# A change to a kernel

A Trainium2 kernel in raw Bass. Each change is traced through the code before it is run; then its result is given, and at the end why.

## The inputs

From the reference program:

~~~python
D_MODEL = 1024
BATCH = 1
SEQ = 512
DEPTH = 1
NSA_HEADS = 8
NSA_GROUPS = 2
HEADS_PER_GROUP = NSA_HEADS // NSA_GROUPS
HEAD_DIM = 64
NSA_WIDTH = NSA_HEADS * HEAD_DIM
KV_WIDTH = NSA_GROUPS * HEAD_DIM
CMP_BLOCK = 32
CMP_STRIDE = 16
CMP_HIDDEN = 256
SEL_BLOCK = 64
SEL_TOPK = 16
WINDOW = 512
Q_BLOCK = 64
ROPE_THETA = 10000.0
FORCED_SCORE = 1.0e4
NEG = -1.0e30
S5_WIDTH = D_MODEL // 2
S5_GROUP = 16
S5_GROUPS = S5_WIDTH // S5_GROUP
S5_STATE = 64
DT_MIN = 1.0e-3
DT_MAX = 1.0e-1
N_BRANCHES = 2
RMS_EPS = 1.0e-6
D_IN = NSA_WIDTH + 6 * KV_WIDTH + 3 * NSA_HEADS + NSA_WIDTH + 2 * S5_WIDTH + N_BRANCHES * D_MODEL
kernel_name = "hybrid_nsa_s5_gated_block"
~~~

The reference program's inputs, by name, type and shape:

~~~text
x: float32 [1, 512, 1024]
norm_g: float32 [1, 1024]
w_in: float32 [1, 1024, 4888]
cmp_pos_k: float32 [1, 32, 64]
cmp_pos_v: float32 [1, 32, 64]
cmp_w1_k: float32 [1, 2048, 256]
cmp_w2_k: float32 [1, 256, 64]
cmp_w1_v: float32 [1, 2048, 256]
cmp_w2_v: float32 [1, 256, 64]
s5_lam_re: float32 [1, 32, 64]
s5_lam_im: float32 [1, 32, 64]
s5_log_dt: float32 [1, 32]
s5_b_re: float32 [1, 32, 64, 16]
s5_b_im: float32 [1, 32, 64, 16]
s5_c_re: float32 [1, 32, 16, 64]
s5_c_im: float32 [1, 32, 16, 64]
s5_d: float32 [1, 512]
w_glu: float32 [1, 512, 512]
b_glu: float32 [1, 512]
w_proj_nsa: float32 [1, 512, 1024]
w_proj_s5: float32 [1, 512, 1024]
w_out: float32 [1, 1024, 1024]
final_g: float32 [1024]
~~~

## The kernel

This version passes the check below. Parts that the changes do not touch are left out, as marked.

~~~python
from contextlib import ExitStack
import concourse.bass as bass
from concourse import mybir
F32 = mybir.dt.float32
F32R = mybir.dt.float32r
ALU = mybir.AluOpType
ACT = mybir.ActivationFunctionType
AX_X = mybir.AxisListType.X
P = 128
T, D = 512, 1024
NT = T // P
KT = D // P
HEADS, GROUPS, DH = 8, 2, 64
HPG = HEADS // GROUPS
NC = 32
S5W = 512
SG, SC, SN = 32, 16, 64
CH = 4
NCH = T // CH
RUN, NRUN = 8, NCH // 8
RUN2 = 4
GP = SG // 2
# ... lines 23 to 28 left out
COL = dict(q=0, kc=512, vc=640, ksl=768, vsl=896, kwi=1024, vwi=1152, gl=1280, gn=1304, u=1816, gs=2328,
           mga=2840, mgb=3864)
VAL_N = 2 * P + 3 * HEADS
NRAW, NSPLIT = 3, 2
# ... lines 33 to 41 stand in the diff
    b += [(f"wo{q}_{h}", 1) for q in range(4) for h in range(2)]
    return b
F_LOW_AFTER = ["gn2", "glu1", "gn3", "pb0"]
# ... lines 45 to 57 left out
def fill_pieces():
    at = {}
    for job, (s0, s1) in FILL.items():
        n = 4 if job[:3] == "glu" else KT
        cuts = [n * k // (s1 - s0 + 1) for k in range(s1 - s0 + 2)]
# ... lines 63 to 68 stand in the diff
    uses, reads, jobs = [0] * 8, [0] * 8, {}
    def use(job, bank, nreads=1, nfills=1):
        before = reads[bank]
        uses[bank] += nfills
        reads[bank] += nreads
        jobs[job] = (bank, before, uses[bank], reads[bank])
    ring = [0]
    def pj(job, nreads=1, banks=tuple(range(8))):
# ... lines 77 to 82 left out
    use("B", 2, 4)
    for r in range(2):
        use(f"CT{r}", 3 + r, 3)
# ... lines 86 to 94 stand in the diff
    use("kc", 0, 8)
    use("TT0", 2)
# ... lines 97 to 117 stand in the diff
        w = s - LAG
        if s < NS:
            for g in range(GROUPS):
# ... lines 121 to 126 left out
        for job in FILL:
# ... lines 128 to 138 left out
def build_program(nc, a, out):
# ... lines 140 to 151 left out
    J = bank_plan()
    ctx = ExitStack()
    with ctx:
        def sb(name, shape, dt=F32):
            return ctx.enter_context(nc.sbuf_tensor(name, shape, dt))
        def shared(name, size, *sets):
            made = {}
            for tensors in sets:
                with ExitStack() as once:
                    for n, shape, dt in tensors:
                        made[n] = once.enter_context(nc.sbuf_tensor(n, shape, dt))
            sb(name, [P, size])
            return made
        hT_hi = sb("hT_hi", [P, KT, T], F32R)
        hT_lo = sb("hT_lo", [P, KT, T], F32R)
        raw = sb("raw", [P, NRAW, BLK])
# ... lines 168 to 174 left out
        qr = sb("qr", [P, HPG, T])
        m = shared("room_q", 2048, [("qn", [P, HPG, T], F32)], [("tmp", [P, 4, T], F32)])
        qn, tmp = m["qn"], m["tmp"]
        sg_nsa = tmp[:, 2:4, :]
        m = shared("room_k", 1024, [("bb", [P, 2, GP, SC], F32)], [("kr", [P, 2, T], F32)], [("gfin", [P, D], F32)])
        bb, kr, gfin = m["bb"], m["kr"], m["gfin"]
        m = shared("room_v", 1024, [("c_nat", [P, 2, 4, SN], F32)],
                   [("v_tok", [P, NT, 2, P], F32)])
        c_nat, v_tok = m["c_nat"], m["v_tok"]
        m = shared("room_flat", 2048,
                   [("flat_k", [P, 16, GROUPS, NC], F32), ("flat_v", [P, 16, GROUPS, NC], F32)],
# ... lines 186 to 196 stand in the diff
                   [("prob", [P, 4, GROUPS, T], F32)],
                   [("m_hi", [P, KT, T], F32R)])
        b_rows, E, WT, prob, m_hi = m["b_rows"], (m["E_re"], m["E_nim"]), m["WT"], m["prob"], m["m_hi"]
# ... lines 200 to 203 left out
        X, z_hi, z_lo, m_lo = m["X"], m["z_hi"], m["z_lo"], m["m_lo"]
        m = shared("room_4", 4096,
                   [("rows", [P, 7, P], F32), ("dt_in", [P, 2], F32)],
                   [("TT", [P, GP, CH, SC], F32)],
                   [("yT", [P, 4, T], F32)],
# ... lines 209 to 218 stand in the diff
        m = shared("room_6", 512, [("CS", [P, SG, SC], F32)], [("v_blk", [P, GROUPS, HPG * DH], F32)])
        CS, v_blk = m["CS"], m["v_blk"]
        causal = sb("causal", [P, T])
        ident = sb("ident", [P, P])
        CT = sb("CT", [P, 2, GP, SC])
# ... lines 224 to 229 left out
        hid = sb("hid", [P, 2, 2, GROUPS * NC])
# ... lines 231 to 244 left out
        bank = [ctx.enter_context(nc.psum_tensor(f"bank{i}", [P, 512], F32)) for i in range(8)]
        sx_a, sx_b = bank[5], bank[6]
        table_at = {}
        for n, count in (("pw", CH), ("pq", RUN), ("ps", RUN2)):
            first = sum(2 * c * GP for _, c in table_at.values())
            table_at[n] = (first, count)
        def power_table(tile, n):
            first, count = table_at[n]
# ... lines 253 to 258 stand in the diff
        drained = [sem(f"bank{i}_drained") for i in range(8)]
        x_in = [sem(f"x{i}_in") for i in range(NT)]
        ident_in, consts_in, rows_in, dt_row_in, dt_spread, b_in, c_in, cmp_in, x_again, gfin_in, g_in_loaded = (sem(n) for n in (
            "ident_in", "consts_in", "rows_in", "dt_row_in", "dt_spread", "b_in", "c_in", "cmp_in", "x_again", "gfin_in", "g_in_loaded"))
        raw_full = [sem(f"raw{i}_full") for i in range(NRAW)]
        hi_done, lo_done, part_used = (sem(n) for n in ("w_hi_done", "w_lo_done", "w_part_used"))
        ssq_done, var_done, sqrt_done, xs_done, hhi_done = (sem(n) for n in (
            "ssq_done", "variance_done", "sqrt_done", "x_scaled", "hT_hi_done"))
        dve, act = sem("dve_chain"), sem("act_chain")
        s5_dt, s5_arg, s5_act, bb_built, w_first, w_built, e_built = (sem(n) for n in (
            "s5_dt", "s5_arguments", "s5_functions", "bb_built", "W_first_lag", "W_built", "E_built"))
# ... lines 270 to 275 stand in the diff
            "cmp_shifted", "cmp_exp", "cmp_masked", "exp_done", "prob_done", "pv_done"))
        bias_done, th_done, f_split, oT_split, m_split, r_done, fin_sq, fin_var, fin_sqrt, rg_done, root_done, stored = (sem(n) for n in (
            "half_bias_done", "tanh_done", "f_split", "oT_split", "merged_split", "residual_done", "final_squares", "final_variance",
            "final_sqrt", "times_gain", "final_root", "stored"))
        y_ready = [sem(f"out{i}_ready") for i in range(NT)]
        zhi_done, fhi_done = sem("z_hi_done"), sem("f_hi_done")
        kc_zero = sem("kcT_zeroed")
        ohi_done = sem("oT_hi_done")
        inv_done = sem("inverse_root_done")
        u_scr = nc.dram_tensor("u_scratch", (S5W, CH, NCH), F32, kind="Internal").ap()
        y_scr = nc.dram_tensor("y_scratch", (S5W, CH, NCH), F32, kind="Internal").ap()
        w4 = W[:, :, :, :].rearrange("p (q r) e c -> p r q e c", r=2)
        def bk(job):
            return bank[J[job][0]]
        def open_bank(eng, job):
            b, before, _, _ = J[job]
            if before:
                eng.wait_ge(drained[b], before)
        def fill(ins, job):
            ins.then_inc(filled[J[job][0]], 1)
        def wait_fill(eng, job):
            b, _, fills, _ = J[job]
# ... lines 298 to 303 stand in the diff
        def last_job(name):
            base = name.rstrip("0123456789")
# ... lines 306 to 308 left out
            if base in ("pa", "pb"):
                return f"{base[1].upper()}{2 * int(n) + 1}"
# ... lines 311 to 317 stand in the diff
                return f"V{NT - 1}" if n == "2" else None
            return name
        part_at = {n: k + 1 for k, n in enumerate(n for n, _ in blocks if last_job(n) is None)}
        def wait_used(eng, name):
            if last_job(name) is None:
                eng.wait_ge(part_used, part_at[name])
            else:
# ... lines 325 to 331 stand in the diff
        def block_source(name):
            w_in = a["w_in"][0]
# ... lines 334 to 353 left out
        def view(buf, s, dims):
            return buf[:, s, 0:dims[0] * dims[1]].rearrange("p (k n) -> p k n", n=dims[1])
# ... lines 356 to 360 left out
        def _(sp):
# ... lines 362 to 367 left out
            def u_from_scratch():
                sp.wait_ge(u_out, 64)
                for m in range(4):
                    wait_drained(sp, f"WT{m}")
                wait_drained(sp, "KR")
                by_pos = u_scr.rearrange("(q r c) s k -> r s c q k", r=2, c=SC)
                for par in range(2):
                    for e in range(CH):
                        row = SN * par + SC * e
                        sp.dma_start(U_sh[row:row + SC], by_pos[par, CH - 1 - e]).then_inc(u_in, 16)
            def y_through_scratch():
                for m in range(8):
                    wait_drained(sp, f"Y{m}")
# ... lines 381 to 390 stand in the diff
                for r, n in enumerate(("s5_c_re", "s5_c_im")):
                    load(c_nat[:, r], a[n][0].rearrange("g c p -> (g c) p").rearrange("(t q) p -> q t p", q=P), c_in)
# ... lines 393 to 398 left out
            for k, (name, split) in enumerate(blocks):
                if k == NRAW:
                    small_loads()
                if k >= NRAW:
                    before, was_split = blocks[k - NRAW]
                    if was_split:
                        sp.wait_ge(lo_done, split_at[before] + 1)
                    else:
                        wait_used(sp, before)
                src, dims = block_source(name)
                dst, full = view(raw, k % NRAW, dims), raw_full[k % NRAW]
# ... lines 410 to 417 stand in the diff
                                     w[:, :, c + HPG * DH * g:c + HPG * DH * g + DH]).then_inc(full, 16)
                elif name[:2] == "pa":
                    c = 256 * int(name[2])
                    for g in range(GROUPS):
                        w = a["w_proj_nsa"][0, HPG * DH * g:HPG * DH * g + HPG * DH, c:c + 256]
# ... lines 423 to 428 stand in the diff
                    u_from_scratch()
                if name == "gn1":
                    y_through_scratch()
                if name == "pb1":
                    sp.wait_ge(oT_split, 4)
                    sp.dma_start(r_sb[:, :, :], a["x"][0].rearrange("(i p) d -> p i d", p=P)).then_inc(x_again, 16)
                    sp.dma_start(gfin[:, :], a["final_g"].partition_broadcast(P)).then_inc(gfin_in, 16)
            for i in range(NT):
                sp.wait_ge(y_ready[i], 1)
                sp.dma_start(out[0, P * i:P * i + P, :], r_sb[:, i, :]).then_inc(stored, 16)
            sp.wait_ge(stored, 16 * NT)
        @block.gpsimd
        def _(pl):
# ... lines 442 to 471 left out
        def _(ac):
# ... lines 473 to 491 left out
            def after(name):
                if split_at[name] + NSPLIT < len(split_names):
                    split_hi(split_at[name] + NSPLIT)
            def evacuate(job, dst, src, func=ACT.Copy, **kw):
                wait_fill(ac, job)
                drain(nc.scalar.activation(dst, src, func, **kw), job)
# ... lines 498 to 514 left out
            wait_drained(ac, "PAR")
            nc.scalar.activation(s5p[:, 0, :], pcol[:, 2 * GP:3 * GP], ACT.Exp).then_inc(s5_dt, 1)
            ac.wait_ge(s5_arg, 1)
            nc.scalar.activation(s5p[:, 3, :], s5p[:, 1, :], ACT.Exp).then_inc(s5_act, 1)
            nc.scalar.activation(s5p[:, 4, :], s5p[:, 2, :], ACT.Sin).then_inc(s5_act, 1)
            nc.scalar.activation(s5p[:, 5, :], s5p[:, 2, :], ACT.Sin, scale=0.5).then_inc(s5_act, 1)
# ... lines 521 to 524 left out
            ac.wait_ge(bb_built, 2)
            for ri in range(2):
# ... lines 527 to 540 stand in the diff
            after("kc")
            for k in range(2):
                evacuate(f"TT{k}", TT[:, :, 2 * k:2 * k + 2, :].rearrange("p g j c -> p j g c"),
                         bk(f"TT{k}")[:, :].rearrange("p (j g c) -> p j g c", j=2, c=SC))
# ... lines 545 to 575 stand in the diff
            def tanh_free(user):
                if tanh_user[0]:
                    wait_drained(ac, tanh_user[0])
                tanh_user[0] = user
            def fill_part(job):
                kind, t = job[:-1], int(job[-1])
                wait_fill(ac, job)
                tanh_free(job)
                bias = half_bias[:, t:t + 1] if kind == "glu" else 0.0
                nc.scalar.activation(tmp[:, 0, :], bk(job)[:, :], ACT.Tanh, scale=0.5, bias=bias).then_inc(th_done, 1)
# ... lines 586 to 643 left out
        def _(pe):
# ... lines 645 to 654 left out
            def channel_major(job, name, wait_hT=False, kts=(0, KT)):
                w = weights(name)
                if kts[0] == 0:
                    open_bank(pe, job)
                for kt in range(*kts):
                    if wait_hT:
                        wait_drained(pe, f"xT{kt}")
                    ins = mm3(bk(job)[:, :], [v[:, kt, :] for v in w], hT(kt), kt == 0, kt == KT - 1)
                if kts[1] == KT:
                    fill(ins, job)
# ... lines 665 to 722 left out
            for k in range(2):
                open_bank(pe, f"TT{k}")
                for jj in range(2):
                    j = 2 * k + jj
                    down = shift[:, j, :] if j < CH - 1 else ident[:, :]
                    ins = nc.tensor.matmul(bk(f"TT{k}")[:, 256 * jj:256 * jj + 256], down,
                                           KR[:, :, :].rearrange("p g c -> p (g c)"), start=True, stop=True,
                                           skip_group_check=True)
                fill(ins, f"TT{k}")
            channel_major("vc", "vc")
# ... lines 733 to 750 stand in the diff
                    if n == 0:
                        open_bank(pe, f"V{i}")
                    for kt in range(k0, k1):
                        ins = mm3(bk(f"V{i}")[:, 0:VAL_N], hT(kt, slice(P * i, P * i + P)), [v[:, kt - k0, :] for v in w],
                                  kt == 0, kt == KT - 1)
                    if n == 2:
# ... lines 757 to 803 stand in the diff
            for m in range(2):
                open_bank(pe, f"SCC{m}")
                for ii in range(2):
                    i = 2 * m + ii
                    for r in range(HPG):
                        c = (ii * HPG + r) * GROUPS * NC
                        ins = nc.tensor.matmul(bk(f"SCC{m}")[:, c:c + GROUPS * NC], qn[:, r, P * i:P * i + P],
                                               kcT[:, :, :].rearrange("p g c -> p (g c)"), start=True, stop=True,
                                               skip_group_check=True)
                fill(ins, f"SCC{m}")
            wait_drained(pe, "TT0")
# ... lines 815 to 835 stand in the diff
                                            for i in range(NT)])
            wait_drained(pe, "VCMP")
            def scores(s):
# ... lines 839 to 841 left out
                for i, c in tile_offsets(tiles):
                    n = P * (i + 1)
                    for g in range(GROUPS):
                        rows = slice(DH * g, DH * g + DH)
# ... lines 846 to 864 left out
            def weighted_values(w):
                r, b, tiles = steps[w]
                o = bk(f"O{r}")
                if w % 6 == 0:
                    open_bank(pe, f"O{r}")
                    for g in range(GROUPS):
                        wait_drained(pe, f"PET{g}")
                        nc.tensor.matmul(o[DH * g:DH * g + DH, :], v_blk[:, g, DH * r:DH * r + DH],
                                         peT[:, g].rearrange("p i q -> p (i q)"), start=True, stop=False, skip_group_check=True)
                for g in range(GROUPS):
                    wait_drained(pe, f"PT{g}_{w}")
                col = 0
                for kt, at in blocks_of(tiles):
                    n = P * len(at)
                    for g in range(GROUPS):
                        ins = nc.tensor.matmul(o[DH * g:DH * g + DH, P * at[0][0]:P * at[0][0] + n],
                                               v_tok[:, kt, b, DH * g:DH * g + DH], probT[:, 2 * (w % 2) + g, col:col + n],
                                               start=False, stop=(kt == tiles[-1]), skip_group_check=True)
# ... lines 883 to 889 stand in the diff
            for s in range(NS + LAG + 1):
                w = s - LAG
# ... lines 892 to 936 left out
        def _(ve):
# ... lines 938 to 943 left out
            def tt(o, x, y, op):
                link(V.tensor_tensor(o, x, y, op))
# ... lines 946 to 949 left out
            MUL, ADD, SUB = ALU.mult, ALU.add, ALU.subtract
# ... lines 951 to 1017 left out
            for o, (z0, z1), op in ((bb[:, 0], (ZRE, ZIM), SUB), (bb[:, 1], (ZIM, ZRE), ADD)):
                drain(V.tensor_tensor(ta, b_re, per_channel(z0), MUL), "B")
                ins = V.tensor_tensor(tb, b_im, per_channel(z1), MUL)
# ... lines 1021 to 1049 left out
            halves = (slice(0, GP // 2), slice(GP // 2, GP))
            for ri in range(2):
                for h, qs in enumerate(halves):
                    pa, pb = products(CH - 1, bb[:, 0], bb[:, 1], ri == 1, qs)
                    for par in range(2):
                        rows = slice(SN * par, SN * par + SN)
                        V.tensor_tensor(w4[SN * ri:SN * ri + SN, par, qs, 1:CH, :], pa[rows], pb[rows],
                                        ADD if ri else SUB).then_inc(w_built, 1)
                    ve.wait_ge(w_built, 4 * ri + 2 * h + 2)
            def build_e():
                for cross, op in ((False, ADD), (True, SUB)):
                    for h, qs in enumerate(halves):
                        pa, pb = products(CH, CT[:, 0], CT[:, 1], cross, qs)
# ... lines 1063 to 1097 stand in the diff
                wait_fill(ve, job)
                for jp in range(2):
                    to = slice(DH * jp, DH * jp + DH)
                    for g in range(GROUPS):
                        src = bk(job)[DH * g:DH * g + DH, :].rearrange("p (n k j) -> p j k n", k=8, j=2)
                        for kh in range(2):
                            ins = V.tensor_tensor(flat[to, 8 * kh:8 * kh + 8, g, 0:NC - 1], src[:, jp, :, kh:kh + NC - 1],
                                                  pos[to, r, 8 * kh:8 * kh + 8].unsqueeze(2).broadcast_to((DH, 8, NC - 1)),
                                                  ADD)
                            drain(ins, job)
            wait_drained(ve, "vc")
# ... lines 1109 to 1157 left out
            V.tensor_scalar(gate[:, :, :, :], gate[:, :, :, :], 1.0, None, ADD).then_inc(gate_done, 1)
            ve.wait_ge(vz_done, 1)
            wait_fill(ve, "VCMP")
            for r in range(HPG):
# ... lines 1162 to 1168 stand in the diff
                for ii in range(2):
                    i = 2 * m + ii
                    src = bk(job)[:, 256 * ii:256 * ii + 256].rearrange("p (r g c) -> p g r c", g=GROUPS, c=NC)
                    drain(V.tensor_tensor(e_cmp[:, i].rearrange("p (g r) c -> p g r c", g=GROUPS), src,
# ... lines 1173 to 1177 left out
                V.tensor_tensor(e, e, low.unsqueeze(3).broadcast_to((P, 2, HEADS, NC)), SUB).then_inc(cs_done, 1)
# ... lines 1179 to 1317 left out
def shape_constants():
    import numpy as np
    f = np.float32
    half = DH // 2
# ... lines 1322 to 1329 stand in the diff
    t = (np.arange(NT)[None, :] * P + np.arange(P)[:, None])[:, :, None]
    c = np.arange(NC)[None, None, :]
# ... lines 1332 to 1334 left out
    shift = np.stack([np.eye(P, k=SC * (CH - 1 - j), dtype=f) * (half_of[:, None] == half_of[None, :]) for j in range(CH - 1)],
                     axis=1).astype(f)
# ... lines 1337 to 1355 left out
~~~

## The check

Each version is built for the chip and then run in the instruction-level simulator with its race detector on. The run must end, and the outputs must be finite and agree with the reference within bounds. A version can fail by a data race, a semaphore race, a deadlock, NaN or inf, wrong values, a read of memory that it has not written, or a refusal by the build. The simulator fills memory that was never written with NaN and refuses most reads of bytes that still belong to an earlier tile.

## Change 1, to the kernel above

~~~diff
--- before.py
+++ after.py
@@ -33,9 +33,10 @@
 BLK = 1024
 def weight_blocks():
     b = [(f"u{t}", 1) for t in range(4)] + [(f"q{t}", 1) for t in range(4)]
-    b += [(n, 1) for n in ("ksl", "kwi", "kc", "vc", "val0", "val1", "val2")]
-    b += [(f"w1k{i}", 0) for i in range(4)] + [(f"w1v{i}", 0) for i in range(4)]
-    b += [(n, 1) for n in ("gs0", "gs1", "gs2", "gs3", "gn0", "gn1", "glu0", "gn2", "glu1", "gn3")]
+    b += [(n, 1) for n in ("ksl", "kwi", "kc", "vc")]
+    for i, n in enumerate(("val0", "val1", "val2", "gs0")):
+        b += [(n, 1), (f"w1k{i}", 0), (f"w1v{i}", 0)]
+    b += [(n, 1) for n in ( "gs1", "gs2", "gs3", "gn0", "gn1", "glu0", "gn2", "glu1", "gn3")]
     for dp in range(4):
         b += [(f"pb{dp}", 1), (f"mgb{2 * dp}", 1), (f"mgb{2 * dp + 1}", 1)]
         b += [(f"pa{dp}", 1), (f"mga{2 * dp}", 1), (f"mga{2 * dp + 1}", 1)]
@@ -63,6 +64,7 @@
         for k in range(s1 - s0 + 1):
             at[s0 + k] = (job, cuts[k], cuts[k + 1])
     return at
+SWAP_BEHIND = ["q3", "ksl", "kwi", "kc", "vc", "val0"]
 D_TERM_AT, GELU_AT, Z_SPLIT_AT = (4, 5), (5, 6), (6, 7)
 LAG = 3
 def bank_plan():
@@ -86,9 +88,9 @@
     for t, b in ((1, 0), (2, 1), (3, 0)):
         use(f"u{t}", b)
     for t, b in enumerate((3, 4, 2, 0)):
-        use(f"q{t}", b, 8)
-    use("ksl", 1, 5)
-    use("kwi", 3, 5)
+        use(f"q{t}", b, 2)
+    use("ksl", 1, 2)
+    use("kwi", 3, 2)
     for m in range(4):
         use(f"WT{m}", (4, 2)[m % 2])
     use("KR", 4)
@@ -97,21 +99,23 @@
     use("TT1", 4)
     use("vc", 1, 8)
     for m in range(8):
-        use(f"S{m}", (2, 4, 3)[m % 3])
+        use(f"S{m}", (2, 4, 3)[m % 3], 1 + m % 2)
     for i, b in enumerate((2, 4, 3, 0)):
         use(f"V{i}", b, 2)
-    for n, b in (("HK", 1), ("HV", 2), ("HT", 4)):
-        use(n, b)
-    use("KCMP", 3, GROUPS)
+    use("H", 1, 2)
+    use("gs0", 2)
+    use("HT", 4)
+    use("gs1", 3)
+    use("gs2", 1)
+    use("KCMP", 4, GROUPS)
     use("VCMP", 0, 4)
-    for t, b in enumerate((1, 2, 4, 3)):
-        use(f"gs{t}", b)
-    for m in range(2):
-        use(f"SCC{m}", 1 + m, 2)
+    use("gs3", 2)
+    for m, b in enumerate((3, 1)):
+        use(f"SCC{m}", b, 2)
     for m in range(8):
-        use(f"Y{m}", 3 + m % 5)
-    for g in range(GROUPS):
-        use(f"PET{g}", 3 + g)
+        use(f"Y{m}", (2, 4, 5, 6, 7)[m % 5])
+    for g, b in enumerate((3, 1)):
+        use(f"PET{g}", b)
     steps = attention_steps()
     NS = len(steps)
     for s in range(NS + LAG + 1):
@@ -186,11 +190,11 @@
                    [("peT", [P, GROUPS, NT, P], F32), ("e_cmp", [P, NT, HEADS, NC], F32)])
         flat_k, flat_v, peT, e_cmp = (m[n] for n in ("flat_k", "flat_v", "peT", "e_cmp"))
         m = shared("room_1", 4096,
-                   [("W", [P, SG, CH, SC], F32), ("pb_sb", [P, 512], F32)],
+                   [("W", [P, SG, CH, SC], F32), ("pb_sb", [P, 512], F32), ("k_swap", [P, 2, T], F32)],
                    [("U_sh", [P, GP, NCH], F32), ("Y_sb", [P, GP, NCH], F32)],
                    [("oT_hi", [P, 4, T], F32R), ("oT_lo", [P, 4, T], F32R)])
-        W, pb_sb, U_sh, Y_sb, oT_hi, oT_lo = (
-            m[n] for n in ("W", "pb_sb", "U_sh", "Y_sb", "oT_hi", "oT_lo"))
+        W, pb_sb, k_swap, U_sh, Y_sb, oT_hi, oT_lo = (
+            m[n] for n in ("W", "pb_sb", "k_swap", "U_sh", "Y_sb", "oT_hi", "oT_lo"))
         m = shared("room_2", 4096,
                    [("b_rows", [P, 2, P, SC], F32)],
                    [("E_re", [P, GP, CH, SC], F32), ("E_nim", [P, GP, CH, SC], F32), ("WT", [P, GP, P], F32)],
@@ -209,10 +213,10 @@
                    [("f_hi", [P, 4, T], F32R), ("f_lo", [P, 4, T], F32R)])
         par_rows, dt_in = m["rows"], m["dt_in"]
         TT, yT, f_hi, f_lo = (m[n] for n in ("TT", "yT", "f_hi", "f_lo"))
-        m = shared("room_t", 2048, [("rope", [P, 4, T], F32)], [("z", [P, 4, T], F32)])
+        m = shared("room_t", 2048, [("rope", [P, 3, T], F32)], [("z", [P, 4, T], F32)])
         rope, z = m["rope"], m["z"]
-        m = shared("room_m", 2048, [("swapped", [P, 4, T], F32)], [("sg_s5", [P, 4, T], F32)])
-        swapped, sg_s5 = m["swapped"], m["sg_s5"]
+        m = shared("room_m", 2048, [("q_swap", [P, HPG, T], F32)], [("sg_s5", [P, 4, T], F32)])
+        q_swap, sg_s5 = m["q_swap"], m["sg_s5"]
         m = shared("room_5", 640, [("KR", [P, GP, SC], F32), ("shift", [P, CH - 1, P], F32)],
                    [("hidn", [GROUPS * NC, 2, 256], F32)])
         KR, shift, hidn = m["KR"], m["shift"], m["hidn"]
@@ -253,6 +257,7 @@
             return tile[:, first:first + 2 * count * GP].rearrange("p (r k q) -> p r k q", r=2, k=count)
         pw_sb, pq_sb, ps_sb = (power_table(powers_sb, n) for n in ("pw", "pq", "ps"))
         pw, pq, ps = (power_table(bank[7], n) for n in ("pw", "pq", "ps"))
+        sin_ps = bank[7]
         def sem(name):
             return ctx.enter_context(nc.semaphore(name))
         filled = [sem(f"bank{i}_filled") for i in range(8)]
@@ -270,6 +275,7 @@
         u_out, u_in, scan_done, y_out, y_in, yd_done, z_done, z_split = (sem(n) for n in (
             "u_scratch_out", "U_in", "scan_done", "y_scratch_out", "y_in", "y_with_D", "z_done",
             "z_split"))
+        swap_in, sin_set = [sem(f"halves{n}_swapped_in") for n in range(HPG + 2)], sem("sine_in_psum")
         qr_done, kr_done, gate_done, flat_zero, vz_done = (sem(n) for n in (
             "q_roped", "k_roped", "gates_done", "flat_zeroed", "v_blk_zeroed"))
         cs_done, ce_done, cm_done, e_done, p_done, pv_done = (sem(n) for n in (
@@ -298,6 +304,9 @@
             eng.wait_ge(filled[b], fills)
         def drain(ins, job):
             ins.then_inc(drained[J[job][0]], 1)
+        def wait_copied(eng, job):
+            b, before, _, _ = J[job]
+            eng.wait_ge(drained[b], before + 1)
         def wait_drained(eng, job):
             b, _, _, reads = J[job]
             eng.wait_ge(drained[b], reads)
@@ -311,7 +320,7 @@
             if base in ("mga", "mgb"):
                 return f"M{base[2].upper()}{n}"
             if name[:3] == "w1k" or name[:3] == "w1v":
-                return f"H{name[2].upper()}" if name[3] == "3" else None
+                return "H" if name[3] == "3" else None
             if name[:2] == "wo":
                 return f"W{name[2]}_1" if name[4] == "1" else None
             if base == "val":
@@ -325,7 +334,7 @@
                 wait_fill(eng, last_job(name))
         raw_count, count = {}, [0] * NRAW
         for k, (n, _) in enumerate(blocks):
-            count[k % NRAW] += 32 if n[:3] == "val" or n[:2] in ("gn", "pa") else 16
+            count[k % NRAW] += 32 if n[:3] == "val" or n[:2] in ("gn", "pa") or n[0] == "q" else 16
             raw_count[n] = count[k % NRAW]
         def slot(name):
             return split_at[name] % NSPLIT
@@ -381,10 +390,17 @@
                 by_pos = y_scr.rearrange("(q r c) s k -> r s c q k", r=2, c=SC)
                 for par in range(2):
                     for j in range(CH):
-                        row = SN * par + SC * j
-                        sp.dma_start(by_pos[par, j], Y_sb[row:row + SC]).then_inc(y_out, 16)
-                sp.wait_ge(y_out, 16 * 2 * CH)
+                        for h in range(2):
+                            row = SN * (par if h == 0 else 1 - par) + SC * j
+                            gps = slice(GP // 2 * h, GP // 2 * h + GP // 2)
+                            sp.dma_start(by_pos[par, j][:, gps], Y_sb[row:row + SC, gps]).then_inc(y_out, 16)
+                sp.wait_ge(y_out, 16 * 4 * CH)
                 sp.dma_start(yT[:, :, :], y_scr.rearrange("(t p) s k -> p t (s k)", p=P)).then_inc(y_in, 16)
+            def swap_halves(n, job, dst, src):
+                wait_copied(sp, job)
+                for at in range(4):
+                    to = 32 * (at ^ 1)
+                    sp.dma_start(dst[to:to + 32], src[32 * at:32 * at + 32]).then_inc(swap_in[n], 16)
             def load(dst, src, s):
                 sp.dma_start(dst, src).then_inc(s, 16)
             def small_loads():
@@ -410,8 +426,8 @@
                 if name[:3] == "val":
                     sp.dma_start(dst[:, :, 0:P], src[:, :, COL["vsl"]:COL["vsl"] + P]).then_inc(full, 16)
                     sp.dma_start(dst[:, :, P:VAL_N], src[:, :, COL["vwi"]:COL["vwi"] + VAL_N - P]).then_inc(full, 16)
-                elif name[:2] == "gn":
-                    c = COL["gn"] + DH * int(name[2])
+                elif name[:2] == "gn" or name[0] == "q":
+                    c = COL[name[:-1]] + DH * int(name[-1])
                     w = a["w_in"][0].rearrange("(kt p) n -> p kt n", p=P)
                     for g in range(GROUPS):
                         sp.dma_start(dst[:, :, DH * g:DH * g + DH],
@@ -423,6 +439,12 @@
                         sp.dma_start(dst[DH * g:DH * g + DH], w.rearrange("(r d) n -> d r n", d=DH)).then_inc(full, 16)
                 else:
                     sp.dma_start(dst, src).then_inc(full, 16)
+                if name in SWAP_BEHIND:
+                    n = SWAP_BEHIND.index(name)
+                    if n < HPG:
+                        swap_halves(n, f"q{n}", q_swap[:, n, :], qn[:, n, :])
+                    else:
+                        swap_halves(n, ("ksl", "kwi")[n - HPG], k_swap[:, n - HPG, :], kr[:, n - HPG, :])
                 if name == "q3":
                     u_to_scratch()
                 if name == "vc":
@@ -527,14 +549,16 @@
                 for par in range(2):
                     nc.scalar.activation(w4[SN * ri:SN * ri + SN, par, :, 0, :], bb[SN * par:SN * par + SN, ri], ACT.Copy)\
                         .then_inc(w_first, 1)
+            def copy_out(job, dst, scale):
+                evacuate(job, dst, bk(job)[:, :], scale=scale)
+                after(job)
             for t in range(4):
-                g = t // 2
-                for half in range(2):
-                    evacuate(f"q{t}", qn[DH * g:DH * g + DH, 2 * (t % 2) + half, :],
-                             bk(f"q{t}")[DH * half:DH * half + DH, :], scale=-0.125)
-                after(f"q{t}")
-            after("ksl")
-            after("kwi")
+                copy_out(f"q{t}", qn[:, t, :], -0.125)
+                if t == 1:
+                    ac.wait_ge(w_built, 8)
+                    nc.scalar.activation(sin_ps[:, :], rope[:, 2, :], ACT.Copy).then_inc(sin_set, 1)
+            for b, job in enumerate(("ksl", "kwi")):
+                copy_out(job, kr[:, b, :], 1.0)
             for m in range(4):
                 evacuate(f"WT{m}", WT[:, 4 * m:4 * m + 4, :].rearrange("p a b -> p (a b)"), bk(f"WT{m}")[:, :])
             evacuate("KR", KR[:, :, :].rearrange("p a b -> p (a b)"), bk("KR")[:, 0:GP * SC])
@@ -545,31 +569,41 @@
             after("vc")
             for m in range(8):
                 ri, quarter = m % 2, m // 2
-                evacuate(f"S{m}", X[:, ri, 4 * quarter:4 * quarter + 4, 1:RUN + 1, :].rearrange("p q j m -> p q (j m)"),
-                         bk(f"S{m}")[:, :].rearrange("p (q k) -> p q k", k=NCH))
+                into = X[:, ri, 4 * quarter:4 * quarter + 4, 1:RUN + 1, :].rearrange("p q j m -> p q (j m)")
+                src = bk(f"S{m}")[:, :].rearrange("p (q k) -> p q k", k=NCH)
+                if ri == 0:
+                    evacuate(f"S{m}", into, src)
+                else:
+                    for par in range(2):
+                        evacuate(f"S{m}", into[SN * par:SN * par + SN], src[SN * (1 - par):SN * (1 - par) + SN])
             after("val0")
             for i in range(NT):
                 evacuate(f"V{i}", v_tok[:, i].rearrange("p b c -> p (b c)"), bk(f"V{i}")[:, 0:2 * P])
                 evacuate(f"V{i}", gate[:, i].rearrange("p h b -> p (h b)"), bk(f"V{i}")[:, 2 * P:VAL_N], ACT.Tanh, scale=0.5)
-            for r, n in enumerate(("HK", "HV")):
-                evacuate(n, hidn[:, r, :], bk(n)[0:GROUPS * NC, 0:256], ACT.Gelu_apprx_tanh)
             after("val1")
             after("val2")
+            ac.wait_ge(kr_done, 2)
+            def gate_s5(t):
+                evacuate(f"gs{t}", sg_s5[:, t, :], bk(f"gs{t}")[:, :], ACT.Silu)
+                after(f"gs{t}")
+            gate_s5(0)
+            for r, n in enumerate(("HK", "HV")):
+                evacuate("H", hidn[:, r, :], bk("H")[SN * r:SN * r + SN, 0:256], ACT.Gelu_apprx_tanh)
             evacuate("HT", hid[:, :, :, :].rearrange("p r h n -> p (r h n)"), bk("HT")[:, 0:256])
+            gate_s5(1)
             ac.wait_ge(kc_zero, 1)
             for g in range(GROUPS):
                 rows = slice(DH * g, DH * g + DH)
                 evacuate("KCMP", kcT[rows, g, :], bk("KCMP")[rows, 0:NC])
-            ac.wait_ge(kr_done, 2)
-            for t in range(4):
-                evacuate(f"gs{t}", sg_s5[:, t, :], bk(f"gs{t}")[:, :], ACT.Silu)
-                after(f"gs{t}")
+            gate_s5(2)
+            gate_s5(3)
             for m in range(2):
                 ac.wait_ge(cs_done, m + 1)
                 e = e_cmp[:, 2 * m:2 * m + 2]
                 nc.scalar.activation(e, e, ACT.Exp, scale=-1.0).then_inc(ce_done, 1)
             for m in range(8):
-                evacuate(f"Y{m}", Y_sb[:, 2 * m:2 * m + 2, :].rearrange("p a b -> p (a b)"), bk(f"Y{m}")[:, 0:2 * NCH])
+                gp = GP // 2 * (m % 2) + m // 2 * 2
+                evacuate(f"Y{m}", Y_sb[:, gp:gp + 2, :].rearrange("p a b -> p (a b)"), bk(f"Y{m}")[:, 0:2 * NCH])
             for g in range(GROUPS):
                 evacuate(f"PET{g}", peT[:, g].rearrange("p i q -> p (i q)"), bk(f"PET{g}")[:, :])
             tanh_user = [None]
@@ -733,18 +767,21 @@
             pe.wait_ge(u_in, 16 * 2 * CH)
             for m in range(4):
                 wait_drained(pe, f"WT{m}")
-            for m in range(8):
-                ri, quarter = m % 2, m // 2
-                open_bank(pe, f"S{m}")
+            for quarter in range(4):
+                for ri in range(2):
+                    open_bank(pe, f"S{2 * quarter + ri}")
                 for k in range(4):
                     gp = 4 * quarter + k
-                    for par in range(2):
-                        rows = slice(SN * par, SN * par + SN)
-                        ins = nc.tensor.matmul(bk(f"S{m}")[rows, NCH * k:NCH * k + NCH],
-                                               WT[rows, gp, SN * ri:SN * ri + SN], U_sh[rows, gp, :],
-                                               start=True, stop=True, skip_group_check=True)
-                fill(ins, f"S{m}")
-            for n in range(3):
+                    for ri in range(2):
+                        for par in range(2):
+                            rows = slice(SN * par, SN * par + SN)
+                            to = SN * (par if ri == 0 else 1 - par)
+                            ins = nc.tensor.matmul(bk(f"S{2 * quarter + ri}")[to:to + SN, NCH * k:NCH * k + NCH],
+                                                   WT[rows, gp, SN * ri:SN * ri + SN], U_sh[rows, gp, :],
+                                                   start=True, stop=True, skip_group_check=True)
+                            if k == 3 and par == 1:
+                                fill(ins, f"S{2 * quarter + ri}")
+            def token_values(n):
                 w = weights(f"val{n}")
                 k0, k1 = VAL_KT[n]
                 for i in range(NT):
@@ -757,47 +794,59 @@
                         fill(ins, f"V{i}")
                 if n < 2:
                     ins.then_inc(part_used, 1)
-            pe.wait_ge(flat_zero, 2)
-            for r, (n, flat) in enumerate((("k", flat_k), ("v", flat_v))):
-                job = "H" + n.upper()
-                wait_drained(pe, {"k": "kc", "v": "vc"}[n])
-                open_bank(pe, job)
-                for i in range(4):
+            def compress(i):
+                pair = (("k", flat_k), ("v", flat_v))
+                if i == 0:
+                    pe.wait_ge(flat_zero, 2)
+                    wait_drained(pe, "kc")
+                    wait_drained(pe, "vc")
+                    open_bank(pe, "H")
+                w1 = {}
+                for n, _ in pair:
                     k = block_at[f"w1{n}{i}"]
                     pe.wait_ge(raw_full[k % NRAW], raw_count[f"w1{n}{i}"])
-                    w1 = view(raw, k % NRAW, (4, 256))
-                    for kk in range(4):
-                        ins = nc.tensor.matmul(bk(job)[0:GROUPS * NC, 0:256], flat[:, 4 * i + kk].rearrange("p g n -> p (g n)"),
-                                               w1[:, kk, :], start=(i == 0 and kk == 0), stop=(i == 3 and kk == 3))
-                    if i < 3:
-                        ins.then_inc(part_used, 1)
-                fill(ins, job)
-            wait_drained(pe, "HK")
-            wait_drained(pe, "HV")
+                    w1[n] = view(raw, k % NRAW, (4, 256))
+                for kk in range(4):
+                    for r, (n, flat) in enumerate(pair):
+                        ins = nc.tensor.matmul(bk("H")[SN * r:SN * r + SN, 0:256], flat[:, 4 * i + kk].rearrange("p g n -> p (g n)"),
+                                               w1[n][:, kk, :], start=(i == 0 and kk == 0), stop=(i == 3 and kk == 3),
+                                               skip_group_check=True)
+                        if kk == 3 and i < 3:
+                            ins.then_inc(part_used, 1)
+                        elif kk == 3 and r == 1:
+                            fill(ins, "H")
+            for n in range(3):
+                token_values(n)
+                compress(n)
+            channel_major("gs0", "gs0")
+            compress(3)
+            channel_major("gs1", "gs1")
+            wait_drained(pe, "H")
             open_bank(pe, "HT")
             for r in range(2):
                 for half in range(2):
                     c = 64 * (2 * r + half)
                     ins = nc.tensor.transpose(bk("HT")[:, c:c + 64], hidn[:, r, P * half:P * half + P], ident[0:64, 0:64])
             fill(ins, "HT")
+            channel_major("gs2", "gs2")
             pe.wait_ge(cmp_in, 16 * 2)
             wait_drained(pe, "HT")
             open_bank(pe, "KCMP")
-            for g in range(GROUPS):
-                for half in range(2):
+            for half in range(2):
+                for g in range(GROUPS):
                     ins = nc.tensor.matmul(bk("KCMP")[DH * g:DH * g + DH, 0:NC], w2[:, 0, half, :],
-                                           hid[:, 0, half, NC * g:NC * g + NC], start=(half == 0), stop=(half == 1))
+                                           hid[:, 0, half, NC * g:NC * g + NC], start=(half == 0), stop=(half == 1),
+                                           skip_group_check=True)
             fill(ins, "KCMP")
             open_bank(pe, "VCMP")
-            for r in range(HPG):
-                for g in range(GROUPS):
+            for g in range(GROUPS):
+                for r in range(HPG):
                     for half in range(2):
                         ins = nc.tensor.matmul(bk("VCMP")[NC * r:NC * r + NC, DH * g:DH * g + DH],
                                                hid[:, 1, half, NC * g:NC * g + NC], w2[:, 1, half, :],
-                                               start=(half == 0), stop=(half == 1))
+                                               start=(half == 0), stop=(half == 1), skip_group_check=True)
             fill(ins, "VCMP")
-            for t in range(4):
-                channel_major(f"gs{t}", f"gs{t}")
+            channel_major("gs3", "gs3")
             wait_drained(pe, "KCMP")
             for t in range(4):
                 wait_drained(pe, f"q{t}")
@@ -815,21 +864,26 @@
             wait_drained(pe, "TT1")
             pe.wait_ge(scan_done, 1)
             pe.wait_ge(e_built, 4)
-            for m in range(8):
-                open_bank(pe, f"Y{m}")
+            for n in range(4):
+                for h in range(2):
+                    open_bank(pe, f"Y{2 * n + h}")
                 for k in range(2):
-                    gp = 2 * m + k
-                    halves = [(slice(SN * par, SN * par + SN), bk(f"Y{m}")[SN * par:SN * par + SN, NCH * k:NCH * k + NCH])
-                              for par in range(2)]
-                    for rows, dst in halves:
+                    quads = []
+                    for h in range(2):
+                        for par in range(2):
+                            to = SN * (par if h == 0 else 1 - par)
+                            quads.append((h, par, GP // 2 * h + 2 * n + k, slice(SN * par, SN * par + SN),
+                                          bk(f"Y{2 * n + h}")[to:to + SN, NCH * k:NCH * k + NCH]))
+                    for h, par, gp, rows, dst in quads:
                         nc.tensor.matmul(dst, TT[rows, gp].rearrange("p j c -> p (j c)"), U_sh[rows, gp, :],
                                          start=True, stop=False, skip_group_check=True)
                     for ri in range(2):
-                        for rows, dst in halves:
+                        for h, par, gp, rows, dst in quads:
                             ins = nc.tensor.matmul(dst, E[ri][rows, gp].rearrange("p j c -> p (j c)"),
                                                    X[rows, ri, gp, 0:RUN, :].rearrange("p j m -> p (j m)"), start=False, stop=(ri == 1),
                                                    skip_group_check=True)
-                fill(ins, f"Y{m}")
+                            if k == 1 and ri == 1 and par == 1:
+                                fill(ins, f"Y{2 * n + h}")
             pe.wait_ge(cm_done, 1)
             for g in range(GROUPS):
                 four_transposes(f"PET{g}", [e_cmp[:, i, HPG * g:HPG * g + HPG, :].rearrange("p h c -> p (h c)")
@@ -883,7 +937,7 @@
                         if kt == tiles[-1]:
                             ins.then_inc(pv_done, 1)
                     col += n
-            pe.wait_ge(qr_done, 8)
+            pe.wait_ge(qr_done, HPG)
             pe.wait_ge(kr_done, 2)
             for i in range(NT):
                 wait_drained(pe, f"V{i}")
@@ -1063,35 +1117,22 @@
                         V.tensor_tensor(E[int(cross)][:, qs], pa, pb, op).then_inc(e_built, 1)
                         ve.wait_ge(e_built, 2 * int(cross) + h + 1)
             ve.wait_ge(consts_in, 16 * 4)
-            for t in range(4):
-                job, g = f"q{t}", t // 2
-                ve.wait_ge(drained[J[job][0]], J[job][1] + 2)
-                dst = slice(DH * g, DH * g + DH)
-                for half in range(2):
-                    r = 2 * (t % 2) + half
-                    src = slice(DH * half, DH * half + DH)
-                    drain(V.tensor_tensor(qr[dst, r, :], bk(job)[src, :], rope[src, 0, :], MUL), job)
-                    for s in range(2):
-                        src = slice(DH * half + 32 * s, DH * half + 32 * s + 32)
-                        to = slice(DH * g + 32 * (1 - s), DH * g + 32 * (1 - s) + 32)
-                        drain(V.tensor_tensor(swapped[to, r, :], bk(job)[src, :], rope[src, 1, :], MUL), job)
+            ve.wait_ge(sin_set, 1)
+            def rotate(n, job, dst, swap, cos, done, count):
+                wait_copied(ve, job)
+                ve.wait_ge(swap_in[n], 64)
+                drain(V.tensor_tensor(dst, bk(job)[:, :], cos, MUL), job)
+                tt(sx_a[:, :], swap, sin_ps[:, :], MUL)
                 wait_drained(ve, job)
-                for half in range(2):
-                    r = 2 * (t % 2) + half
-                    V.tensor_tensor(qr[dst, r, :], qr[dst, r, :], swapped[dst, r, :], ADD).then_inc(qr_done, 1)
-            ve.wait_ge(qr_done, 8)
+                V.tensor_tensor(dst, dst, sx_a[:, :], ADD).then_inc(done, 1)
+                ve.wait_ge(done, count)
+            for r in range(HPG):
+                rotate(r, f"q{r}", qr[:, r, :], q_swap[:, r, :], rope[:, 0, :], qr_done, r + 1)
             for b, job in enumerate(("ksl", "kwi")):
-                wait_fill(ve, job)
-                drain(V.tensor_tensor(kr[:, b, :], bk(job)[:, :], rope[:, 2, :], MUL), job)
-                for s in range(4):
-                    src = slice(32 * s, 32 * s + 32)
-                    to = slice(32 * (s ^ 1), 32 * (s ^ 1) + 32)
-                    drain(V.tensor_tensor(swapped[to, b, :], bk(job)[src, :], rope[src, 3, :], MUL), job)
-                wait_drained(ve, job)
-                V.tensor_tensor(kr[:, b, :], kr[:, b, :], swapped[:, b, :], ADD).then_inc(kr_done, 1)
+                rotate(HPG + b, job, kr[:, b, :], k_swap[:, b, :], rope[:, 1, :], kr_done, b + 1)
             powers(pq_sb, pw_sb[:, 0, CH - 1], pw_sb[:, 1, CH - 1], RUN)
             powers(ps_sb, pq_sb[:, 0, RUN - 1], pq_sb[:, 1, RUN - 1], RUN2)
-            for dst, src in ((pq, pq_sb), (ps, ps_sb)):
+            for dst, src in ((pw, pw_sb), (pq, pq_sb), (ps, ps_sb)):
                 link(V.tensor_copy(dst[:, :, :, :], src[:, :, :, :]))
             V.tensor_scalar(half_bias[:, :], bias_glu[:, :], 0.5, None, MUL).then_inc(bias_done, 1)
             for r, (job, flat) in enumerate((("kc", flat_k), ("vc", flat_v))):
@@ -1162,7 +1203,7 @@
                 rows = slice(NC * r, NC * r + NC)
                 drain(V.tensor_copy(v_blk[rows, :, DH * r:DH * r + DH],
                                     bk("VCMP")[rows, 0:GROUPS * DH].rearrange("p (g d) -> p g d", g=GROUPS)), "VCMP")
-            wait_fill(ve, "HV")
+            wait_fill(ve, "H")
             for m in range(2):
                 job = f"SCC{m}"
                 wait_fill(ve, job)
@@ -1322,8 +1363,8 @@
     inv_freq = f(10000.0) ** (-np.arange(half, dtype=f) / f(half))
     ang = np.arange(T, dtype=f)[None, :] * inv_freq[:, None]
     cos, sin = np.cos(ang).astype(f), np.sin(ang).astype(f)
-    cos2, sin2 = np.tile(cos, (4, 1)), np.tile(np.concatenate([sin, -sin]), (2, 1))
-    rope = np.stack([cos2 * f(-0.125), sin2 * f(-0.125), cos2, sin2], axis=1)
+    cos2, sin2 = np.tile(cos, (4, 1)), np.tile(np.concatenate([-sin, sin]), (2, 1))
+    rope = np.stack([cos2 * f(-0.125), cos2, sin2], axis=1)
     causal = np.zeros((P, T), f)
     q, k = np.arange(P)[:, None], np.arange(P)[None, :]
     causal[:, T - P:] = np.where(k > q, f(BIG), f(0))
~~~

### Trace

1. Hunks in order.
- `weight_blocks`: `w1k`/`w1v` interleaved with `val0..2`, `gs0`, over 3 raw slots.
- `SWAP_BEHIND`; `bank_plan`: new read counts and banks.
- Rooms: `k_swap` in room_1, `rope` cut to 3 planes, `q_swap` in room_m; `sin_ps = bank[7]`.
- Semaphores `swap_in[0..5]` and `sin_set`; `wait_copied`; `last_job` gives "H".
- SP: q blocks load in two DMAs, `swap_halves`, 16 y stores.
- ACT: `copy_out`, sine copied into bank 7, new S, gs, H and Y order.
- PE: interleaved S, `compress(i)`, gs, KCMP/VCMP, Y.
- DVE: `rotate`, `pw` restored, wait on H. Host: rope constants.

2. Do raw slots and `part_used` survive the reorder? `val0,val1,val2,gs0,gs1` share one slot, with `w1k0..3` then `gs2` in another and `w1v0..3` then `gs3` in the third. PE increments run val0=1, w1k0=2, w1v0=3, val1=4, w1k1=5, w1v1=6, w1k2=7, w1v2=8, the order in which `part_at` numbers them. `gs2` replaces w1k3 and waits for H's fill. At `after("val0")` ACT needs raw val2. SP first needs w1v0 used, so `compress(0)`, which needs the V banks opened (all S drained, earlier on ACT) and vc drained by DVE. No cycle. `after("val1")` needs gs0 behind w1v2, hence `compress(1)`; `after("val2")` needs gs1 behind w1v3, hence `compress(2)`. Both advance.

3. Do the q indices agree? `q{n}` loads columns `DH*n + HPG*DH*g` into half g, so bank row half g holds head 4g+n and `qn[:, n]` matches the old `[DH*g, r]` layout. Each q block has two DMAs and counts 32. Swapping sends quarter `at` to `at^1`. With rows [-sin, sin], the first half gets x1 cos - x2 sin and the second x2 cos + x1 sin. For q the swap source already carries -0.125 and the cosine plane carries the same factor; for k both are 1. Values agree.

4. Can swaps block SP? q0's is behind the q3 load, q1 behind ksl, q2 behind kwi, q3 behind kc, ksl behind vc, kwi behind val0. ACT's `after(q2)` needs raw ksl, and SP by then needs only the q0 copy. `after(kwi)` needs vc, after the q3 swap, whose copy is earlier on ACT. S2 opens bank 3 after kwi drains; that needs swap 5 after val0, itself after `u_from_scratch`, which needs WT and KR evacuated. ACT does those before S. No cycle. Each swap is four DMAs on its own semaphore, 64 in full, waited before DVE rewrites `kr`.

5. PSUM counts and collisions. q banks 3,4,2,0 have two reads: ACT's copy at before+1, then DVE after `wait_copied`. S odd has two drains, matching `1 + m % 2`. For ri=0, par 0 writes rows 0:64 and par 1 rows 64:128; for ri=1 the reverse, in another bank. Within one filling every bank × quadrant thus sees one row tile, and `open_bank` waits between fillings, which meets the Trainium skill's PSUM page rule on row tiles. Y repeats this: Y0/Y1 banks 2/4, Y4/Y5 banks 7/2, Y6/Y7 banks 4/5. Within k, TT starts and E accumulates before k=1 starts, so cleared bits harm no open sum.

6. H: k lands in partitions 0:64, v in 64:128, so their start flags touch different quadrants. KCMP's groups likewise. VCMP finishes both halves of a column group before the next start. The per-bank order 1: H, gs2, SCC1, PET1; 2: gs0, gs3, Y0; 3: gs1, SCC0, PET0; 4: HT, KCMP, Y1 matches PE's order.

7. Aliases. `k_swap` is at words 2560:3584 of room_1, clear of W and `pb_sb`; `Y_sb` overlays it, and ACT has waited `kr_done` 2 first. `sg_s5` overlays `q_swap` behind the same wait. `e_cmp` overlays `flat_v`, and DVE waits for H, which finishes both flats. The sixteen y stores make 256, as waited; gp = 8h+2n agrees in matmul, copy and store.

8. Bank 7. `sin_ps` overwrites the `pw` table. ACT waits `w_built` 8, and the W build makes 2*2*2 = 8 increments, so its table readers are done. DVE reads sine after `sin_set` and later copies `pw` back. `rotate` never gives DVE two PSUM inputs.

9. Who writes the source of that sine copy? `nc.scalar.activation(sin_ps[:, :], rope[:, 2, :], ACT.Copy)` reads `rope`, an SBUF constant that DVE formerly read, after `ve.wait_ge(consts_in, 16 * 4)`. ACT's new read has only `ac.wait_ge(w_built, 8)`. DVE's `w_built` increments come from `build_w`-type work placed before its `consts_in` wait, so they carry no arrival of the constants. `sin_set` orders ACT before DVE, the wrong direction.

10. Could another wait order it? `after("q1")` waits for a later weight block's `raw_full`, but the DMA page of the Trainium skill says completion is not FIFO per issuing engine, so that is not taken here as proof that the constants landed. The printed ACT waits (PAR, `s5_arg`, `bb_built`, `w_built`) name no `consts_in`. ACT's opening lines are left out and could hold such a wait; nothing printed shows one, and ACT had no printed constant use before this point.

11. Forecast: counters, banks, layouts and queue order close. The remaining fault is the unordered pair of the rope load DMA and ACT's sine read, which the race detector should report first. A hidden earlier wait on ACT would turn this into a pass, so confidence is moderate.

Verdict before the run: it fails with a data race (chance of passing: 45 in 100).

### Result

The version passed the check. It also gave the right result on a Trainium2 chip.

## Why change 1 passed

A near version failed with a semaphore race:

~~~text
SemaphoreRace: DVE (I-4105) waits for semaphore $160 halves_swapped_in >= 64, which can be met by SP (I-82) (incremented it to 16), SP (I-83) (incremented it to 32), SP (I-84) (incremented it to 48), SP (I-85) (incremented it to 64) and also by SP (I-97) (incremented it to 80), SP (I-98) (incremented it to 96), SP (I-99) (incremented it to 112), SP (I-100) (incremented it to 128): on hardware the wait may pass after either.
~~~

From that version to this one (the hunks that bear on the fault; 7 others are left out):

~~~diff
--- before.py
+++ after.py
@@ -276,5 +276,5 @@
             "u_scratch_out", "U_in", "scan_done", "y_scratch_out", "y_in", "y_with_D", "z_done",
             "z_split"))
-        qk_out, swap_in, sin_set = sem("q_and_k_copied"), sem("halves_swapped_in"), sem("sine_in_psum")
+        swap_in, sin_set = [sem(f"halves{n}_swapped_in") for n in range(HPG + 2)], sem("sine_in_psum")
         qr_done, kr_done, gate_done, flat_zero, vz_done = (sem(n) for n in (
             "q_roped", "k_roped", "gates_done", "flat_zeroed", "v_blk_zeroed"))
@@ -391,13 +391,15 @@
                 for par in range(2):
                     for j in range(CH):
-                        row = SN * par + SC * j
-                        sp.dma_start(by_pos[par, j], Y_sb[row:row + SC]).then_inc(y_out, 16)
-                sp.wait_ge(y_out, 16 * 2 * CH)
+                        for h in range(2):
+                            row = SN * (par if h == 0 else 1 - par) + SC * j
+                            gps = slice(GP // 2 * h, GP // 2 * h + GP // 2)
+                            sp.dma_start(by_pos[par, j][:, gps], Y_sb[row:row + SC, gps]).then_inc(y_out, 16)
+                sp.wait_ge(y_out, 16 * 4 * CH)
                 sp.dma_start(yT[:, :, :], y_scr.rearrange("(t p) s k -> p t (s k)", p=P)).then_inc(y_in, 16)
-            def swap_halves(n, dst, src):
-                sp.wait_ge(qk_out, n + 1)
+            def swap_halves(n, job, dst, src):
+                wait_copied(sp, job)
                 for at in range(4):
                     to = 32 * (at ^ 1)
-                    sp.dma_start(dst[to:to + 32], src[32 * at:32 * at + 32]).then_inc(swap_in, 16)
+                    sp.dma_start(dst[to:to + 32], src[32 * at:32 * at + 32]).then_inc(swap_in[n], 16)
             def load(dst, src, s):
                 sp.dma_start(dst, src).then_inc(s, 16)
@@ -1109,5 +1121,5 @@
             def rotate(n, job, dst, swap, cos, done, count):
                 wait_copied(ve, job)
-                ve.wait_ge(swap_in, 64 * (n + 1))
+                ve.wait_ge(swap_in[n], 64)
                 drain(V.tensor_tensor(dst, bk(job)[:, :], cos, MUL), job)
                 tt(sx_a[:, :], swap, sin_ps[:, :], MUL)
~~~

The place most likely to break is the completion count of the new half-swap DMAs. Each swap issues four DMAs, each adding 16. `swap_halves` itself waits only for ACT's copy (`wait_copied(sp, job)`), never for the previous swap to land or for DVE to have consumed it, so two swaps can be in flight.

The near version used one semaphore for all six, with `ve.wait_ge(swap_in, 64 * (n + 1))`. Its message says the wait for 64 could be met by SP I-82 to I-85 and also by I-97 to I-100, which raise the count from 16 to 64 and from 80 to 128: the first and the second swap. DVE could then read a partly landed `q_swap`.

This version makes `swap_in` a list of `HPG + 2`, six semaphores. It increments `swap_in[n]` and waits `ve.wait_ge(swap_in[n], 64)`. Four DMAs of 16 give exactly 64, each semaphore serves one swap, and so only full completion meets the wait.

The rule is in the message and in the Trainium skill's DMA page: two DMAs in flight that share a semaphore can fill each other's count, so each in-flight slot that is waited for separately needs its own. The version passed the check and gave the right result on the chip.

The trace in hindsight. Steps 9, 10 and 11 went wrong. Step 9 said that ACT's read "has only `ac.wait_ge(w_built, 8)`", although ACT's opening lines are left out; step 10 rightly said that those lines could hold a wait. Step 11 still turned "The printed ACT waits (PAR, `s5_arg`, `bb_built`, `w_built`) name no `consts_in`" into a forecast of a race on `rope`. That list was incomplete evidence, and the assumption was that no other chain orders the load before ACT's sine copy. The run reported no such race. Which line orders the pair is not among the printed ones, so the printed code supported only an open question, not a finding.

Step 4 did reach the real risk: "four DMAs on its own semaphore, 64 in full". The lines that show it are `swap_in[n]` in both `swap_halves` and `rotate`. It did not say that swaps overlap in flight, nor why one cumulative count would fail.

The recounted numbers of steps 2, 5, 7 and 8 hold: eight `part_used` values, the Y banks, sixteen y stores making 256, and `w_built` reaching 8.

To carry over. When a change issues several groups of DMAs that can be in flight together, check that each group that is waited for separately has its own completion semaphore and that the wait asks for that group's full count. A wait missing from the printed part of an engine's stream is an open question, not a race.
